# A change to a kernel

A Trainium2 kernel in raw Bass for eight cores. Each change is traced through the code before it is run; then its result is given, and at the end why.

## The inputs

From the reference program:

~~~python
D_MODEL = 1024
BATCH = 16
SEQ = 2048
DEPTH = 1
HEAD_DIM = 64
HEADS_PER_GROUP = 8
DILATED_GROUPS = ((128, 1), (512, 4), (2048, 16))
N_ATTN_HEADS = HEADS_PER_GROUP * len(DILATED_GROUPS)
ATTN_QKV_WIDTH = N_ATTN_HEADS * HEAD_DIM
ATTN_OUT_WIDTH = HEADS_PER_GROUP * HEAD_DIM
N_FOURIER_GROUPS = 4
FOURIER_GROUP_DIM = 128
FOURIER_WIDTH = N_FOURIER_GROUPS * FOURIER_GROUP_DIM
D_FF = 4 * D_MODEL
NUM_BUCKETS = 32
REL_MAX_DISTANCE = 1024
Q_OFF = 0
K_OFF = Q_OFF + ATTN_QKV_WIDTH
V_OFF = K_OFF + ATTN_QKV_WIDTH
F_OFF = V_OFF + ATTN_QKV_WIDTH
GA_OFF = F_OFF + FOURIER_WIDTH
GF_OFF = GA_OFF + D_MODEL
IN_WIDTH = GF_OFF + D_MODEL
DEEPNORM_ALPHA = (2 * DEPTH) ** 0.25
DEEPNORM_BETA = (8 * DEPTH) ** -0.25
LN_EPS = 1e-5
NEG_INF = -1e30
def setup_inputs(seed: int = 0) -> dict:
    key = jax.random.key(seed)
    ks = jax.random.split(key, 16)
    f32 = jnp.float32
    nrm = lambda k, shape, scale: jax.random.normal(k, shape, f32) * scale
    return {
        "x": nrm(ks[0], (BATCH, SEQ, D_MODEL), 1.0),
        "rel_bias": nrm(ks[1], (NUM_BUCKETS, N_ATTN_HEADS), 0.1),
        "w_in": nrm(ks[2], (DEPTH, D_MODEL, IN_WIDTH), D_MODEL ** -0.5),
        "w_fourier_out": nrm(ks[3], (DEPTH, FOURIER_WIDTH, D_MODEL), DEEPNORM_BETA * FOURIER_WIDTH ** -0.5),
        "w_attn_out": nrm(ks[4], (DEPTH, ATTN_OUT_WIDTH, D_MODEL), DEEPNORM_BETA * ATTN_OUT_WIDTH ** -0.5),
        "w_out": nrm(ks[5], (DEPTH, D_MODEL, D_MODEL), DEEPNORM_BETA * D_MODEL ** -0.5),
        "ln1_g": 1.0 + nrm(ks[6], (DEPTH, D_MODEL), 0.02),
        "ln1_b": nrm(ks[7], (DEPTH, D_MODEL), 0.02),
        "w_up": nrm(ks[8], (DEPTH, D_MODEL, D_FF), D_MODEL ** -0.5),
        "b_up": nrm(ks[9], (DEPTH, D_FF), 0.02),
        "w_down": nrm(ks[10], (DEPTH, D_FF, D_MODEL), DEEPNORM_BETA * D_FF ** -0.5),
        "b_down": nrm(ks[11], (DEPTH, D_MODEL), 0.02),
        "ln2_g": 1.0 + nrm(ks[12], (DEPTH, D_MODEL), 0.02),
        "ln2_b": nrm(ks[13], (DEPTH, D_MODEL), 0.02),
    }
~~~

## The kernel

This version passes the check below. Parts that the changes do not touch are left out, as marked.

~~~python
import numpy as np
import ml_dtypes
import concourse.bass as bass
import concourse.mybir as mybir
from concourse.bass_utils import run_bass_kernel_spmd
F32 = mybir.dt.float32
BF16 = mybir.dt.bfloat16
AF = mybir.ActivationFunctionType
ALU = mybir.AluOpType
NCORES = 8
S = 2048
D = 1024
# ... lines 13 to 29 left out
    __slots__ = ("eng", "fn", "deps", "dma", "sem", "val", "signal", "idx")
class KB:
# ... lines 32 to 42 left out
    def op(self, eng, fn, reads=(), writes=(), dma=False, is_out=False, after=()):
        o = Op()
        o.eng, o.fn, o.dma, o.signal, o.idx = eng, fn, dma, False, self.n
# ... lines 46 to 91 left out
    def emit(self):
# ... lines 93 to 126 left out
        with nc.Block() as block:
            @block.sync
            def _(eng):
                run("sp", eng)
            @block.scalar
            def _(eng):
                run("act", eng)
            @block.vector
            def _(eng):
                run("dve", eng)
            @block.gpsimd
            def _(eng):
                run("pool", eng)
            @block.tensor
            def _(eng):
                run("pe", eng)
class Mem:
# ... lines 144 to 146 left out
    def at(self, name, start, nbytes, nres=1):
# ... lines 148 to 167 left out
    def free(self, *names):
        for nm in names:
            hit = [reg for reg in self.regions if reg[4] == nm and reg[3]]
            assert len(hit) == 1, nm
            hit[0][3] = False
    def view(self, off, dtype, shape, parts=128, p0=0):
# ... lines 174 to 197 left out
def build(debug=None, nseq=NSEQ):
    nc = bass.Bass("TRN2", target_bir_lowering=False)
    kb = KB(nc)
    mem = Mem(nc)
# ... lines 202 to 215 left out
    dft_d = din("dft", [2, 2, 128, 8, 512], BF16)
    c1024_d = din("c1024", [1, S], BF16)
# ... lines 218 to 221 left out
    vecb_d = din("vecb", [128, 5, D])
# ... lines 223 to 228 left out
    bank_free = list(range(8))
    def next_bank():
        i = bank_free.pop(0)
        return banks[i], bres[i]
    def bfree(br):
        i = bres.index(br)
        assert i not in bank_free
        bank_free.append(i)
    cur = [0]
    def const(name, dtype, shape, nres=1):
# ... lines 239 to 247 left out
    alt, alt_r = const("alt", BF16, [2])
    wfc, wfc_r = const("wfc", BF16, [8, 516], nres=8)
# ... lines 250 to 254 left out
    def place(s, name, dtype, shape, off, parts=128, nres=1):
        n = 1
        for s_ in shape:
            n *= s_
        nb = n * (4 if dtype == F32 else 2)
        assert off + nb <= TOT, name
        a = BASE + (off if s % 2 == 0 else TOT - off - nb)
        return mem.view(a, dtype, shape, parts), mem.at(name, a, nb, nres)
    def dma(eng, out, in_, reads=(), writes=(), is_out=False, after=()):
        return kb.op(eng, lambda e: e.dma_start(out=out, in_=in_), reads, writes, dma=True, is_out=is_out, after=after)
# ... lines 265 to 271 left out
    def evac_copy(out, in_, reads, writes, scale=None, eng=None):
        if eng is None:
            eng = ("act", "dve")[evac_rr[0] % 2]
            evac_rr[0] += 1
        if eng == "act":
            if scale is None:
                return kb.op("act", lambda e: e.activation(out=out, in_=in_, func=AF.Copy), reads, writes)
            return kb.op("act", lambda e: e.activation(out=out, in_=in_, func=AF.Copy, scale=scale), reads, writes)
        if scale is None:
            return kb.op("dve", lambda e: e.tensor_copy(out=out, in_=in_), reads, writes)
        return kb.op("dve", lambda e: e.tensor_scalar(out=out, in0=in_, scalar1=scale, scalar2=None, op0=ALU.mult),
                     reads, writes)
    def mm(out, lhsT, rhs, start, stop, reads, writes, skip=False):
        if skip:
            return kb.op("pe", lambda e: e.matmul(out, lhsT, rhs, start=start, stop=stop, skip_group_check=True),
                         reads, writes)
        return kb.op("pe", lambda e: e.matmul(out, lhsT, rhs, start=start, stop=stop), reads, writes)
    class Ring:
        def __init__(self, n, nbuf, load):
            self.n, self.nbuf, self.load, self.nxt = n, nbuf, load, 0
        def need(self, k):
            lim = min(self.n - 1, k + self.nbuf - 1)
            while self.nxt <= lim:
                self.load(self.nxt, self.nxt % self.nbuf)
                self.nxt += 1
# ... lines 297 to 305 left out
    def emit_scratch_casts(n):
        for _ in range(n):
# ... lines 308 to 310 left out
    den_s = nc.dram_tensor("den_s", [1, 2 * S], F32).ap()
    rden_s = nc.dram_tensor("rden_s", [1, 2 * S], F32).ap()
    den_sr = [Res("den_s")]
    rden_sr = [Res("rden_s")]
    class _Stop(Exception):
        pass
# ... lines 317 to 323 stand in the diff
        q = Seq()
        q.xT, q.xT_r = place(s, "xT", BF16, [8, S], 0, nres=5)
        q.wv, q.wv_r = place(s, "wv", BF16, [2, 8, 512], 32768, nres=2)
        q.wqk, q.wqk_r = place(s, "wqk", BF16, [2, 2, 8, 128], 65536, nres=2)
        q.tab, q.tab_r = place(s, "tab", BF16, [3, 1024], 73728, nres=3)
# ... lines 329 to 335 stand in the diff
        q.wv_ring = Ring(3, 2, lambda k, b: dma("pool", q.wv[:, b], wv_d[k], after=q.gate, writes=[q.wv_r[b]]))
        q.tab_ring = Ring(12, 3, load_tab)
        q.jobs = [lambda: q.wv_ring.load(0, 0), lambda: load_x(0, 0, 256, [q.xT_r[0]]),
                  lambda: load_x(0, 256, 512, [q.xT_r[4]]), lambda: load_x(1, 0, 512, [q.xT_r[1]]),
                  lambda: q.wqk_ring.load(0, 0), lambda: load_x(2, 0, 512, [q.xT_r[2]]),
                  lambda: load_x(3, 0, 512, [q.xT_r[3]]), lambda: q.tab_ring.load(0, 0),
# ... lines 342 to 348 left out
    if True:
        def run_seq(s):
            q_ = nxt_q.pop(s)
            xT, xT_r = q_.xT, q_.xT_r
            wv, wv_r, wv_ring = q_.wv, q_.wv_r, q_.wv_ring
            wqk, wqk_r, wqk_ring = q_.wqk, q_.wqk_r, q_.wqk_ring
# ... lines 355 to 363 stand in the diff
            def wfc_steps():
                kb.op("dve", lambda e: e.memset(wfc[:, :, 260:516:64], 0.0), writes=wfc_r)
                for dc in range(8):
                    bk, br = next_bank()
                    for j in range(4):
                        mm(bk[:, j * 128:(j + 1) * 128], wft[:, j, dc * 128:(dc + 1) * 128],
                           ccsc[:, 0:128], j == 0, True, wft_r + ccsc_r, [br], skip=True)
                        if j == 3:
                            def ev(bk=bk, br=br, dc=dc):
                                v = bk[:, :].rearrange("p (j n) -> p j n", j=4)
                                evac_copy(wfc[:, dc, 0:256].rearrange("p (j n) -> p j n", j=4),
                                          v[:, :, 0:64], [br], [wfc_r[dc]], eng="act")
                                evac_copy(wfc[:, dc, 256:260].unsqueeze(2), v[:, :, 64:65], [br], [wfc_r[dc]],
                                          eng="act")
                                evac_copy(wfc[:, dc, 260:516].rearrange("p (j n) -> p j n", j=4)[:, :, 1:64],
                                          v[:, :, 65:128], [br], [wfc_r[dc]], eng="act")
                                bfree(br)
                            late.append(ev)
                        yield
            late = []
# ... lines 384 to 386 left out
            def v_chunk_steps(g, d, nkc, c, eng):
                seg, kc = c // nkc, c % nkc
                t0 = (128 * kc) * d + seg
                if len(bank_free) < 2:
                    run_late()
                bk, br = next_bank()
                for dc in range(8):
                    if d == 1:
                        lhsT = xT[:, dc, t0:t0 + 128]
                        xres = [xT_r[0 if t0 < 256 else 4]] if t0 < 512 else [xT_r[t0 // 512]]
                    elif d == 4:
                        lhsT = xT[:, dc, t0:t0 + 509:4]
                        xres = xr_of(kc)
                    else:
                        lhsT = xT[:, dc, seg:S:16]
                        xres = xT_r
# ... lines 403 to 410 stand in the diff
                        else:
                            late.append(ev)
                    yield
            qk, qk_r = place(s, "qk", BF16, [2, 2, S], 132864, nres=4)
            def proj_block(k, which, tq, eng):
                d = GROUPS[pairs[k][1]][1]
                wb = k % 2
                if len(bank_free) < 2:
                    run_late()
                bk, br = next_bank()
                for dc in range(8):
                    mm(bk[:, :], wqk[:, wb, which, dc, :], xT[:, dc, tq * 512:(tq + 1) * 512],
                       dc == 0, dc == 7, xr_of(tq) + [wqk_r[wb]], [br])
                    if dc == 7:
                        dst = qk[:, wb, which, :].rearrange("p (r l) -> p r l", r=d)[
                            :, :, tq * 512 // d:(tq + 1) * 512 // d]
                        src = bk[:, :].rearrange("p (m r) -> p r m", r=d)
                        def ev(dst=dst, src=src, bk=bk, br=br, which=which):
                            evac_copy(dst, src, [br], [qk_r[wb * 2 + which]],
                                      scale=(0.125 if which == 0 else None), eng=eng)
                            bfree(br)
                        if eng is None:
                            ev()
                        else:
                            late.append(ev)
                    yield
            def run_late():
# ... lines 438 to 444 stand in the diff
                        pass
                    run_late()
                for t2 in ((), (0, 1), (2,), (3,))[tq]:
                    for which in range(2):
                        for _ in proj_block(0, which, t2, None):
                            pass
            if s == 0:
# ... lines 452 to 458 stand in the diff
            acc0, acc0_r = place(s, "acc0", F32, [2, S], 149248, parts=65, nres=2)
# ... lines 460 to 472 stand in the diff
            def norm_dma(pp_):
                acc, acc_r = accs[pp_ % 2]
                dma("sp", den_s, acc[64:65, :, :].rearrange("o e t -> o (e t)"), reads=acc_r, writes=den_sr)
                dma("sp", rd, den_s.rearrange("o (p j) -> (o p) j", j=32), reads=den_sr, writes=rd_r)
            def norm_rec():
                kb.op("dve", lambda e: e.reciprocal(out=rd, in_=rd), rd_r, rd_r)
                dma("sp", rden_s.rearrange("o (p j) -> (o p) j", j=32), rd, reads=rd_r, writes=rden_sr)
                dma("sp", rbc.rearrange("p e t -> p (e t)"), rden_s.to_broadcast([64, 2 * S]), reads=rden_sr, writes=rbc_r)
# ... lines 481 to 493 stand in the diff
                wqk_ring.need(k)
                for which in range(2):
                    for tq in range(4):
                        for _ in proj_block(k, which, tq, eng):
                            yield
            def v_steps(g, eng=None):
                d = GROUPS[g][1]
                wv_ring.need(g)
                ones_col(g)
# ... lines 503 to 508 stand in the diff
                        yield
# ... lines 510 to 530 stand in the diff
                        kT = qk[b0:b0 + 64, wb, 1, :]
                        qkres = [qk_r[wb * 2], qk_r[wb * 2 + 1]]
                        visits = []
                        for c in range(16):
                            seg, kc = c // nkc, c % nkc
                            qa, qb = max(0, 128 * kc - 64), min(L, 128 * kc + 192)
# ... lines 537 to 541 left out
                            visits.append((c, seg * L + qa, qb - qa, j0, bank_i, bcol))
# ... lines 543 to 575 left out
                        for (c, q0, w, j0, bank_i, bcol) in visits:
                            pos = q0
                            while pos < q0 + w:
                                ot = pos // 512
                                end = min(q0 + w, (ot + 1) * 512)
                                pieces.append((bank_i, c, ot, pos, end, bcol + pos - q0))
                                total[ot] += 1
                                pos = end
                        queue = []
                        cur = [0, 0, None]
                        def emit_pv(bi, pb, pend):
                            for pc in pieces:
                                if pc[0] == bi:
                                    queue.append(pc + (pb,))
                            while cur[0] < 4:
                                ot = cur[0]
                                ready = [pc for pc in queue if pc[2] == ot]
                                if not ready:
                                    break
                                for pc in ready:
                                    queue.remove(pc)
                                    (b_, c, o_, pos, end, pcol, pb_) = pc
                                    if cur[2] is None:
                                        if not bank_free:
# ... lines 600 to 625 stand in the diff
                                pend.append(merge)
                                cur[0] += 1
                                cur[1], cur[2] = 0, None
                        return nb, emit_qk, emit_exp, emit_pv
                    heads = [make_head(0), make_head(1)]
                    items = [(hd, bi) for bi in range(heads[0][0]) for hd in heads]
                    def qk_pair(ii):
                        gens = [it[0][1](it[1]) for it in items[ii:ii + 2]]
# ... lines 634 to 636 left out
                                    gens.remove(gn)
                    qk_pair(0)
                    dense = dense_for(pair_i)
                    per = NDENSE[pair_i] // len(items)
# ... lines 641 to 648 stand in the diff
                        pb = pt_cnt[0] % 5
                        pt_cnt[0] += 1
                        it[0][2](it[1], pb)
                        for fn in late:
                            fn()
                        late.clear()
                        for mfn in pend:
                            mfn()
# ... lines 657 to 669 stand in the diff
                            next(dense, None)
                        if last is not None:
                            last[0][0][3](last[0][1], last[1], pend)
                        last = (it, pb)
                    for _ in dense:
                        pass
                    for fn in late:
                        fn()
                    late.clear()
                    last[0][0][3](last[0][1], last[1], pend)
                    for mfn in pend:
                        mfn()
                    if s == 0 and pair_i == 3:
# ... lines 683 to 770 stand in the diff
                    evac_copy(psb[:, sb_, :], pb[m][0][:, :], [pb[m][1]], [psb_r[sb_]], eng="act")
                    bfree(pb[m][1])
                for m in range(2):
                    sb_ = 2 * kt + m
# ... lines 775 to 802 stand in the diff
            wout, wout_r = place(s, "wout", BF16, [8, D], 151552)
            wup, wup_r = place(s, "wup", BF16, [2, 8, 512], 102400, nres=2)
            dma("sp", wout, wout_s, reads=wout_sr, writes=wout_r)
# ... lines 806 to 826 stand in the diff
            def ln_fin(sb):
                kb.op("dve", lambda e: e.bn_aggr(
                    out=st[:, sb, 12:14], in_=st[:, sb, 0:12].rearrange("p (a b) -> p a b", a=2)),
                    [st_r[sb]], [st_r[sb]])
                kb.op("dve", lambda e: e.tensor_scalar(
                    out=st[:, sb, 13:14], in0=st[:, sb, 13:14], scalar1=EPS, scalar2=None, op0=ALU.add),
# ... lines 833 to 836 left out
            def nbias(sb):
                kb.op("dve", lambda e: e.scalar_tensor_tensor(
                    out=st[:, sb, 15:16], in0=st[:, sb, 12:13], scalar=-1.0, in1=st[:, sb, 14:15],
                    op0=ALU.mult, op1=ALU.mult), [st_r[sb]], [st_r[sb]])
# ... lines 841 to 892 left out
            def ln2_norm(tq, sub, w):
# ... lines 894 to 907 left out
                kb.op("pool", lambda e: e.tensor_tensor(
                    out=R[:, w:1024], in0=R[:, w:1024], in1=vecb[:, VG2, w:1024], op=ALU.mult),
                    [Rr[0], vecb_r[VG2]], Rr)
                kb.op("pool", lambda e: e.tensor_tensor(
                    out=R[:, w:1024], in0=R[:, w:1024], in1=vecb[:, VB2, w:1024], op=ALU.add),
                    [Rr[0], vecb_r[VB2]], Rr)
                stores.append((lambda dst, srcap, rs: lambda: dma("sp", dst, srcap, reads=rs, is_out=True))(
                    out_d[s, tok, :], R[:, :], Rr))
            for dc in range(8):
                wg_ring.need(dc)
                emit_scratch_casts(1)
# ... lines 919 to 928 stand in the diff
                        bk, br = next_bank()
                        for kc in range(8):
                            mm(bk[:, :], wgt[:, af, kc, :], xT[:, kc, cs], kc == 0, kc == 7,
                               xr_of(tq) + [wgt_r[af]], [br])
                        kb.op("act", (lambda bk, gbuf, af: lambda e: e.activation(
# ... lines 934 to 943 stand in the diff
                    bfree(bra)
# ... lines 945 to 951 stand in the diff
                    bfree(brf)
                    kb.op("dve", (lambda gbuf, dc, cs: lambda e: e.tensor_tensor(
                        out=mergedT[:, dc, cs], in0=t12[:, 0, :], in1=t12[:, 1, :], op=ALU.add))(gbuf, dc, cs),
                        [t12_r[0], t12_r[1]], [mergedT_r[dc if dc < 7 else 7 + tq]])
# ... lines 956 to 959 left out
            if debug is not None and debug[0] == "mergedT" and s == 0:
                finish_debug(mergedT, mergedT_r)
            mem.free("xT", "attnT", "reft", "wao", "wfo", "wgB", "gts", "t12")
# ... lines 963 to 970 stand in the diff
            wdx = []
            VC, VG2, VB2 = range(3)
            def load_vecb():
                for q in range(3):
                    dma("sp", vecb[:, q], vecb_d[:, 2 + q, :], writes=[vecb_r[q]])
                kb.op("dve", lambda e: e.scalar_tensor_tensor(
                    out=vecb[:, VC], in0=vb1, scalar=ALPHA, in1=vecb[:, VC], op0=ALU.mult, op1=ALU.add),
                    vb1_r + [vecb_r[VC]], [vecb_r[VC]])
            def up_fg(tq, fg):
                k = tq * 8 + fg
                wup_ring.need(k)
# ... lines 982 to 1118 left out
def host_inputs(x, rel_bias, w_in, w_fourier_out, w_attn_out, w_out, ln1_g, ln1_b, w_up, b_up, w_down, b_down,
# ... lines 1120 to 1122 left out
    Q, K_, V_, F_, GA, GF = 0, 1536, 3072, 4608, 5120, 6144
    def tile_w(w):
        return np.ascontiguousarray(w.reshape(8, 128, -1).transpose(1, 0, 2))
    wqk = np.stack([np.stack([tile_w(w_in[:, Q + 128 * p:Q + 128 * (p + 1)]),
# ... lines 1127 to 1131 left out
    wfr = np.asarray(w_fourier_out, f32)[0].reshape(4, 128, D)
# ... lines 1133 to 1140 left out
    wdn = np.ascontiguousarray(wd.reshape(4, 8, 128, 2, 512).transpose(3, 0, 2, 1, 4)).reshape(8, 128, 8, 512)
    rb = np.asarray(rel_bias, f32)
    i = np.arange(128)[:, None]
    j = np.arange(256)[None, :]
    rel = i - j + 64
# ... lines 1146 to 1152 stand in the diff
            t_ = np.where(valid, rb[bk, 8 * g + 2 * pp_ + e2], f32(NEG))
            if d == 16:
                tab[k, :, 128 * e2:128 * e2 + 128] = t_[:, 64:192]
            else:
                tab[k, :, 512 * e2:512 * e2 + 512] = np.tile(t_, (1, 2))
    n = np.arange(S, dtype=np.int64)
    ang = 2.0 * np.pi * ((n[:, None] * n[None, :]) % S).astype(np.float64) / S
    cs = np.stack([np.cos(ang), np.sin(ang)]) / np.sqrt(S)
    c1024 = np.ascontiguousarray(cs[0, S // 2:S // 2 + 1, :]).astype(ml_dtypes.bfloat16)
    dft = cs[:, :S // 2, :S // 2].reshape(2, 8, 128, 2, 512).transpose(3, 0, 2, 1, 4)
    alt = np.repeat(cs[0, :128, S // 2:S // 2 + 1], 2, axis=1).astype(ml_dtypes.bfloat16)
    dft = np.ascontiguousarray(dft).astype(ml_dtypes.bfloat16)
# ... lines 1165 to 1169 left out
    def pp(v):
# ... lines 1171 to 1199 left out
~~~

## The check

Each version is built for the chip and then run in the instruction-level simulator with its race detector on. The run must end, and the outputs must be finite and agree with the reference within bounds. A version can fail by a data race, a semaphore race, a deadlock, NaN or inf, wrong values, a read of memory that it has not written, or a refusal by the build. The simulator fills memory that was never written with NaN and refuses most reads of bytes that still belong to an earlier tile.

## Change 1, to the kernel above

~~~diff
--- before.py
+++ after.py
@@ -317,7 +317,8 @@
     def finish_debug(ap, rs):
         dma("sp", dbg_d, ap, reads=rs, is_out=True)
         raise _Stop()
-    pair_order = [4 * g + pp for pp in range(4) for g in range(3)]
+    pairs = [(pp, g) for pp in range(4) for g in ((0, 1, 2) if pp < 3 else (2, 1, 0))]
+    pair_order = [4 * g + pp for pp, g in pairs]
     class Seq:
         pass
     def prefetch(s):
@@ -329,7 +330,7 @@
         def load_x(tq, h0, h1, res):
             dma("pool", q.xT[:, :, tq * 512 + h0:tq * 512 + h1], xt_d[s, tq][:, :, h0:h1], after=q.gate, writes=res)
         def load_tab(k, b):
-            n = 256 if k % 3 == 2 else 1024
+            n = 256 if pairs[k][1] == 2 else 1024
             dma("pool", q.tab[:, b, 0:n], tab_d[k][:, 0:n], after=q.gate, writes=[q.tab_r[b]])
         q.wqk_ring = Ring(12, 2, lambda k, b: dma("pool", q.wqk[:, b], wqk_d[pair_order[k]].rearrange(
             "a p c n -> p a c n"), after=q.gate, writes=[q.wqk_r[b]]))
@@ -355,9 +356,9 @@
             tab, tab_r, tab_ring = q_.tab, q_.tab_r, q_.tab_ring
             def xr_of(tq):
                 return [xT_r[0], xT_r[4]] if tq == 0 else [xT_r[tq]]
-            V, V_r = place(s, "V", BF16, [3, 16, 8, 65], 82944, nres=3)
-            def ones_col(g, V=V, V_r=V_r):
-                kb.op("dve", lambda e: e.memset(V[:, g, :, :, 64:65], 1.0), writes=[V_r[g]])
+            Vs = [place(s, "V%d" % g, BF16, [16, 8, 65], 82944 + 16640 * g) for g in range(3)]
+            def ones_col(g):
+                kb.op("dve", lambda e: e.memset(Vs[g][0][:, :, :, 64:65], 1.0), writes=Vs[g][1])
             ones_col(0)
             if s == 0:
                 wft, wft_r = place(s, "wft", BF16, [4, D], 49152)
@@ -403,8 +404,8 @@
                     mm(bk[:, :], lhsT, wv[:, g % 2, dc, :], dc == 0, dc == 7, xres + [wv_r[g % 2]], [br])
                     if dc == 7:
                         def ev(bk=bk, br=br):
-                            evac_copy(V[:, g, c, :, 0:64], bk[:, :].rearrange("p (h e) -> p h e", h=8), [br],
-                                      [V_r[g]], eng=eng)
+                            evac_copy(Vs[g][0][:, c, :, 0:64], bk[:, :].rearrange("p (h e) -> p h e", h=8), [br],
+                                      Vs[g][1], eng=eng)
                             bfree(br)
                         if eng is None:
                             ev()
@@ -438,7 +439,6 @@
                 for fn in late:
                     fn()
                 late.clear()
-            pairs = [(pp, g) for pp in range(4) for g in range(3)]
             for tq in range(4):
                 for c in range(4 * tq, 4 * tq + 4):
                     for _ in v_chunk_steps(0, 1, 16, c, "act" if (s > 0 and tq < 3) else None):
@@ -452,7 +452,7 @@
                 dma("pool", wft, wft_d, writes=wft_r)
             tab_ring.need(0)
             def tab_exp(k):
-                n = 256 if k % 3 == 2 else 1024
+                n = 256 if pairs[k][1] == 2 else 1024
                 kb.op("act", lambda e: e.activation(out=tab[:, k % 3, 0:n], in_=tab[:, k % 3, 0:n], func=AF.Exp),
                       [tab_r[k % 3]], [tab_r[k % 3]])
             tab_exp(0)
@@ -460,13 +460,13 @@
             acc1_r = []
             acc1 = None
             PTa, PTa_r = place(s, "PT", BF16, [3, 512], 79872, nres=3)
-            PTb, PTb_r = place(s, "PT2", BF16, [2, 512], 198528, nres=2)
+            PTb, PTb_r = place(s, "PT2", BF16, [2, 512], 198656, nres=2)
             PTs = [PTa[:, 0], PTa[:, 1], PTa[:, 2], PTb[:, 0], PTb[:, 1]]
             PT_r = PTa_r + PTb_r
             rbc, rbc_r = place(s, "rbc", F32, [2, S], 165632, parts=64)
             rd, rd_r = place(s, "rd", F32, [32], 182016)
             if s > 0:
-                attn_t = place(s, "attnT", BF16, [4, S], 49152, nres=4)
+                attn_t = place(s, "attnT", BF16, [4, S], 49152, nres=7)
             else:
                 attn_t = None
             accs = [(acc0, acc0_r), None]
@@ -481,13 +481,12 @@
             def norm_mul(pp_, part=None):
                 acc, acc_r = accs[pp_ % 2]
                 attnT, attnT_r = attn_t
-                for e2 in range(2):
-                    for tq in ((0, 1), (2, 3))[part % 2] if part is not None and part // 2 == e2 else (
-                            range(4) if part is None else ()):
+                for tq in range(4) if part is None else (part,):
+                    for e2 in range(2):
                         cs = slice(tq * 512, (tq + 1) * 512)
                         kb.op("dve", (lambda cs, e2: lambda e: e.tensor_tensor(
                             out=attnT[64 * e2:64 * e2 + 64, pp_, cs], in0=acc[0:64, e2, cs], in1=rbc[:, e2, cs],
-                            op=ALU.mult))(cs, e2), [acc_r[e2]] + rbc_r, [attnT_r[pp_]])
+                            op=ALU.mult))(cs, e2), [acc_r[e2]] + rbc_r, [attnT_r[pp_ if pp_ < 3 else 3 + tq]])
             pt_cnt = [0]
             pending_norm = None
             def proj_steps(k, eng=None):
@@ -503,6 +502,46 @@
                 for c in range(16):
                     for _ in v_chunk_steps(g, d, S // d // 128, c, eng):
                         yield
+            H = S // 2
+            def fold(c):
+                b = c % 2
+                lo = 1 if c == 0 else 0
+                x0 = xT[:, :, 128 * c + lo:128 * c + 128]
+                x1 = xT[:, :, S - 128 * c - lo:S - 128 * c - 128:-1]
+                for eo, op in ((0, ALU.add), (1, ALU.subtract)):
+                    kb.op("dve", (lambda b, lo, x0, x1, eo, op: lambda e: e.tensor_tensor(
+                        out=xeo[:, b, eo, :, lo:128], in0=x0, in1=x1, op=op))(b, lo, x0, x1, eo, op),
+                        xT_r, [xeo_r[b]])
+                if c == 0:
+                    kb.op("dve", lambda e: e.tensor_copy(out=xeo[:, 0, 0, :, 0:1], in_=xT[:, :, 0:1]), xT_r, [xeo_r[0]])
+                    kb.op("dve", lambda e: e.memset(xeo[:, 0, 1, :, 0:1], 0.0), (), [xeo_r[0]])
+            def ab_steps():
+                for c in range(8):
+                    for eo, n0, n1 in ((0, 0, 260), (1, 260, 516)):
+                        if len(bank_free) < 2:
+                            run_late()
+                        bk, br = next_bank()
+                        for dc in range(8):
+                            mm(bk[:, 0:n1 - n0], xeo[:, c % 2, eo, dc, :], wfc[:, dc, n0:n1], dc == 0, dc == 7,
+                               [xeo_r[c % 2], wfc_r[dc]], [br])
+                            if dc == 7:
+                                def ev(bk=bk, br=br, c=c, eo=eo, n0=n0, n1=n1):
+                                    evac_copy(AB[:, c, n0:n1], bk[:, 0:n1 - n0], [br], [AB_r[2 * c + eo]], eng="act")
+                                    bfree(br)
+                                    if eo == 1 and c + 2 < 8:
+                                        fold(c + 2)
+                                late.append(ev)
+                            yield
+                bk, br = next_bank()
+                a1024, a1024_r = fx["a1024"]
+                for dc in range(8):
+                    mm(bk[0:1, 0:260], xT[:, dc, H:H + 1], wfc[:, dc, 0:260], dc == 0, dc == 7, xT_r + [wfc_r[dc]], [br])
+                    if dc == 7:
+                        def ev2(bk=bk, br=br):
+                            evac_copy(a1024, bk[0:1, 0:260], [br], a1024_r, eng="act")
+                            bfree(br)
+                        late.append(ev2)
+                    yield
             def dense_for(k):
                 if k < 2:
                     for _ in v_steps(k + 1, "act"):
@@ -510,21 +549,25 @@
                 if k + 1 < len(pairs):
                     for _ in proj_steps(k + 1, "act"):
                         yield
+                if k == 11:
+                    for _ in ab_steps():
+                        yield
                 if s == 0 and k in (2, 3):
                     for _ in range(16):
                         next(wfc_gen, None)
                         yield
             wfc_gen = wfc_steps() if s == 0 else iter(())
-            dftb, dftb_r = place(s, "dftb", BF16, [2, 8, 512], 182144, nres=2)
-            dft_ring = Ring(4, 2, lambda k, b: dma("sp", dftb[:, b], dft_d[k // 2, k % 2], writes=[dftb_r[b]]))
-            NDENSE = [192, 192] + [80 if s == 0 else 64] * 2 + [64] * 7 + [0]
+            fx = {}
+            NDENSE = [192, 192] + [80 if s == 0 else 64] * 2 + [64] * 7 + [144]
+            AB, AB_r = place(s, "AB", BF16, [8, 516], 182144, nres=16)
+            xeo, xeo_r = place(s, "xeo", BF16, [2, 2, 8, 128], 190400, nres=2)
             for pair_i, (pp, g) in enumerate(pairs):
                 if True:
                     win, d = GROUPS[g]
                     L = S // d
                     nkc = L // 128
                     wb = pair_i % 2
-                    def make_head(e2, g=g, d=d, L=L, nkc=nkc, pp=pp, wb=wb, ts=pair_i % 3):
+                    def make_head(e2, g=g, d=d, L=L, nkc=nkc, pp=pp, wb=wb, ts=pair_i % 3, fresh=pair_i % 3 == 0):
                         hg = 2 * pp + e2
                         b0 = 64 * e2
                         qT = qk[b0:b0 + 64, wb, 0, :]
@@ -600,26 +643,26 @@
                                             run_late()
                                         cur[2] = next_bank()
                                     ob, obr = cur[2]
-                                    mm(ob[0:65, pos - ot * 512:end - ot * 512], V[:, g, c, hg, :],
+                                    mm(ob[0:65, pos - ot * 512:end - ot * 512], Vs[g][0][:, c, hg, :],
                                        PTs[pb_][:, pcol:pcol + end - pos],
-                                       cur[1] == 0, False, [V_r[g], PT_r[pb_]], [obr], skip=True)
+                                       cur[1] == 0, False, Vs[g][1] + [PT_r[pb_]], [obr], skip=True)
                                     cur[1] += 1
                                 if cur[1] < total[ot]:
                                     break
                                 ob, obr = cur[2]
                                 def merge(ot=ot, ob=ob, obr=obr):
                                     acc, acc_r = accs[pp % 2]
+                                    src = ob[0:65, :]
                                     if g == 0:
                                         av = acc[:, e2, ot * 512:(ot + 1) * 512]
-                                        kb.op("dve", lambda e: e.tensor_copy(out=av, in_=ob[0:65, :]),
-                                              [obr], [acc_r[e2]])
                                     elif g == 1:
                                         av = acc[:, e2, ot:S:4]
-                                        kb.op("dve", lambda e: e.tensor_tensor(out=av, in0=ob[0:65, :], in1=av, op=ALU.add),
-                                              [obr, acc_r[e2]], [acc_r[e2]])
                                     else:
                                         av = acc[:, e2, :].rearrange("p (n r) -> p r n", r=16)[:, 4 * ot:4 * ot + 4, :]
-                                        src = ob[0:65, :].rearrange("p (j n) -> p j n", j=4)
+                                        src = src.rearrange("p (j n) -> p j n", j=4)
+                                    if fresh:
+                                        kb.op("dve", lambda e: e.tensor_copy(out=av, in_=src), [obr], [acc_r[e2]])
+                                    else:
                                         kb.op("dve", lambda e: e.tensor_tensor(out=av, in0=src, in1=av, op=ALU.add),
                                               [obr, acc_r[e2]], [acc_r[e2]])
                                     bfree(obr)
@@ -641,8 +684,20 @@
                     if pair_i >= 1:
                         emit_scratch_casts(1)
                     tab_ring.need(pair_i)
+                    if pair_i == 10:
+                        mem.free("V2")
+                        fx["dft0"] = place(s, "dft0", BF16, [2, 8, 512], 116224, nres=2)
                     if pair_i == 11:
-                        dft_ring.need(0)
+                        mem.free("V1", "acc0")
+                        fx["dft1"] = place(s, "dft1", BF16, [2, 8, 512], 99584, nres=2)
+                        c1024, c1024_r = place(s, "c1024", BF16, [S], 149248, parts=1)
+                        a1024, a1024_r = place(s, "a1024", BF16, [260], 153344, parts=1)
+                        fx["a1024"] = (a1024, a1024_r)
+                        dma("sp", c1024, c1024_d, writes=c1024_r)
+                    if pair_i >= 10:
+                        tb, tb_r = fx["dft%d" % (pair_i - 10)]
+                        for k in range(2):
+                            dma("sp", tb[:, k], dft_d[pair_i - 10, k], writes=[tb_r[k]])
                     pend = []
                     last = None
                     for ii, it in enumerate(items):
@@ -657,13 +712,14 @@
                         pend = []
                         if ii == 4 and pair_i + 1 < len(pairs):
                             tab_exp(pair_i + 1)
-                        if pending_norm is not None and g == 1:
-                            if ii == 1:
-                                norm_rec()
-                            if 9 <= ii < 13:
-                                norm_mul(pending_norm, ii - 9)
-                            if ii == 12:
+                        if pending_norm is not None and pair_i % 3 == 0 and ii == len(items) - 2:
+                            norm_rec()
+                        if pending_norm is not None and pair_i % 3 == 1 and ii >= len(items) - 4:
+                            norm_mul(pending_norm, ii - len(items) + 4)
+                            if ii == len(items) - 1:
                                 pending_norm = None
+                        if pair_i == 10 and ii in (8, 10):
+                            fold((ii - 8) // 2)
                         if ii % 2 == 0 and ii + 2 < len(items):
                             qk_pair(ii + 2)
                         for _ in range(per):
@@ -683,88 +739,64 @@
                         for _ in wfc_gen:
                             pass
                         mem.free("wft")
-                        attn_t = place(s, "attnT", BF16, [4, S], 49152, nres=4)
+                        attn_t = place(s, "attnT", BF16, [4, S], 49152, nres=7)
                     if pair_i == 2:
                         mem.free("wv")
                         accs[1] = place(s, "acc1", F32, [2, S], 32768, parts=65, nres=2)
-                if g == 2:
+                if pair_i % 3 == 2:
                     norm_dma(pp)
                     pending_norm = pp
-            mem.free("wqk", "tab", "PT", "PT2", "V", "qk", "acc0")
+            mem.free("wqk", "tab", "PT", "PT2", "V0", "qk")
             attnT, attnT_r = attn_t
             wao, wao_r = place(s, "wao", BF16, [4, D], 65536)
             wfo, wfo_r = place(s, "wfo", BF16, [4, D], 73728)
             dma("pool", wao, wao_d, writes=wao_r)
             dma("pool", wfo, wfo_d, writes=wfo_r)
-            H = S // 2
-            xeo, xeo_r = place(s, "xeo", BF16, [3, 2, 8, 128], 149248, nres=3)
-            AB, AB_r = place(s, "AB", BF16, [8, 516], 102400, nres=16)
-            c1024, c1024_r = place(s, "c1024", BF16, [S], 110656, parts=1)
-            a1024, a1024_r = place(s, "a1024", BF16, [260], 114752, parts=1)
             psb, psb_r = place(s, "psb", F32, [4, 512], 132864, nres=4)
-            nyq, nyq_r = place(s, "nyq", BF16, [S], 141056, parts=4)
-            dma("sp", c1024, c1024_d, writes=c1024_r)
-            def fold(c):
-                b = c % 3
-                lo = 1 if c == 0 else 0
-                x0 = xT[:, :, 128 * c + lo:128 * c + 128]
-                x1 = xT[:, :, S - 128 * c - lo:S - 128 * c - 128:-1]
-                for eo, op in ((0, ALU.add), (1, ALU.subtract)):
-                    kb.op("dve", (lambda b, lo, x0, x1, eo, op: lambda e: e.tensor_tensor(
-                        out=xeo[:, b, eo, :, lo:128], in0=x0, in1=x1, op=op))(b, lo, x0, x1, eo, op),
-                        xT_r, [xeo_r[b]])
-                if c == 0:
-                    kb.op("dve", lambda e: e.tensor_copy(out=xeo[:, 0, 0, :, 0:1], in_=xT[:, :, 0:1]), xT_r, [xeo_r[0]])
-                    kb.op("dve", lambda e: e.memset(xeo[:, 0, 1, :, 0:1], 0.0), (), [xeo_r[0]])
-            fold(0)
-            fold(1)
-            bk, br = next_bank()
-            for dc in range(8):
-                mm(bk[0:1, 0:260], xT[:, dc, H:H + 1], wfc[:, dc, 0:260], dc == 0, dc == 7, xT_r + [wfc_r[dc]], [br])
-            evac_copy(a1024, bk[0:1, 0:260], [br], a1024_r, eng="act")
-            bfree(br)
-            for c in range(8):
-                if c + 2 < 8:
-                    fold(c + 2)
-                for eo, n0, n1 in ((0, 0, 260), (1, 260, 516)):
-                    bk, br = next_bank()
-                    for dc in range(8):
-                        mm(bk[:, 0:n1 - n0], xeo[:, c % 3, eo, dc, :], wfc[:, dc, n0:n1], dc == 0, dc == 7,
-                           [xeo_r[c % 3], wfc_r[dc]], [br])
-                    evac_copy(AB[:, c, n0:n1], bk[:, 0:n1 - n0], [br], [AB_r[2 * c + eo]], eng="act")
-                    bfree(br)
-            norm_rec()
+            nyq, nyq_r = place(s, "nyq", BF16, [S], 141056, parts=4, nres=2)
+            reft, reft_r = place(s, "reft", BF16, [4, S], 81920, nres=8)
             AEr = AB_r[0::2]
             AOr = AB_r[1::2]
             msl = ((0, 128), (128, 256), (256, 260))
             for kt in range(2):
                 k0 = kt * 512
                 pb = [next_bank() for _ in range(3)]
-                dft_ring.need(2 * kt)
+                dftb, dftb_r = fx["dft%d" % kt]
                 for c in range(8):
                     for m in range(3):
                         a, z = msl[m]
                         mm(pb[m][0][0:z - a, :], AB[:, c, a:z], dftb[:, 0, c, :], c == 0, False,
-                           AEr + [dftb_r[0]], [pb[m][1]])
+                           [AEr[c], dftb_r[0]], [pb[m][1]])
                 for m in range(3):
                     a, z = msl[m]
                     mm(pb[m][0][0:z - a, :], a1024[0:1, a:z], c1024[0:1, k0:k0 + 512], False, True,
                        a1024_r + c1024_r, [pb[m][1]])
                 if kt == 0:
-                    norm_mul(pending_norm)
-                    mem.free("acc1", "rbc", "rd")
-                    reft, reft_r = place(s, "reft", BF16, [4, S], 32768, nres=4)
+                    bkh, brh = next_bank()
+                    for c in range(9):
+                        for m in range(3):
+                            a, z = msl[m]
+                            if c < 8:
+                                mm(bkh[0:z - a, m:m + 1], AB[:, c, a:z], alt[:, 0:1], c == 0 and m == 0, False,
+                                   [AEr[c]] + alt_r, [brh], skip=True)
+                            else:
+                                mm(bkh[0:z - a, m:m + 1], a1024[0:1, a:z], c1024[0:1, H:H + 1], False, True,
+                                   a1024_r + c1024_r, [brh], skip=True)
+                    evac_copy(nyq[:, H:H + 1], bkh[0:4, 2:3], [brh], [nyq_r[1]], eng="act")
+                    for ch in range(4):
+                        evac_copy(reft[:, ch, H:H + 1], bkh[:, ch % 2:ch % 2 + 1], [brh], [reft_r[2 * ch + 1]], eng="act")
+                    bfree(brh)
+                    norm_rec()
                 qb = [next_bank() for _ in range(2)]
-                dft_ring.need(2 * kt + 1)
                 for c in range(8):
                     for m in range(2):
                         mm(qb[m][0][:, :], AB[:, c, 260 + 128 * m:388 + 128 * m], dftb[:, 1, c, :], c == 0, c == 7,
-                           AOr + [dftb_r[1]], [qb[m][1]])
+                           [AOr[c], dftb_r[1]], [qb[m][1]])
                 bk, br = pb[2]
                 lo = 1 if kt == 0 else 0
                 mir = slice(S - k0 - lo, S - k0 - 512, -1)
-                evac_copy(nyq[:, k0:k0 + 512], bk[0:4, :], [br], nyq_r, eng="act")
-                evac_copy(nyq[:, mir], bk[0:4, lo:512], [br], nyq_r, eng="act")
+                evac_copy(nyq[:, k0:k0 + 512], bk[0:4, :], [br], [nyq_r[kt]], eng="act")
+                evac_copy(nyq[:, mir], bk[0:4, lo:512], [br], [nyq_r[kt]], eng="act")
                 bfree(br)
                 for m in range(2):
                     sb_ = 2 * kt + m
@@ -775,28 +807,19 @@
                     for (ch, sgn, sgm) in ((m, ALU.add, ALU.subtract), (2 + m, ALU.subtract, ALU.add)):
                         kb.op("dve", (lambda ch, sgn, sb_, m, k0, qb: lambda e: e.tensor_tensor(
                             out=reft[:, ch, k0:k0 + 512], in0=psb[:, sb_, :], in1=qb[m][0][:, :], op=sgn))(
-                            ch, sgn, sb_, m, k0, qb), [psb_r[sb_], qb[m][1]], [reft_r[ch]])
+                            ch, sgn, sb_, m, k0, qb), [psb_r[sb_], qb[m][1]], [reft_r[2 * ch + kt]])
                         kb.op("dve", (lambda ch, sgm, sb_, m, mir, lo, qb: lambda e: e.tensor_tensor(
                             out=reft[:, ch, mir], in0=psb[:, sb_, lo:512], in1=qb[m][0][:, lo:512], op=sgm))(
-                            ch, sgm, sb_, m, mir, lo, qb), [psb_r[sb_], qb[m][1]], [reft_r[ch]])
+                            ch, sgm, sb_, m, mir, lo, qb), [psb_r[sb_], qb[m][1]], [reft_r[2 * ch + kt]])
                     bfree(qb[m][1])
-            bk, br = next_bank()
-            for c in range(9):
-                for m in range(3):
-                    a, z = msl[m]
-                    if c < 8:
-                        mm(bk[0:z - a, m:m + 1], AB[:, c, a:z], alt[:, 0:1], c == 0 and m == 0, False,
-                           AEr + alt_r, [br], skip=True)
-                    else:
-                        mm(bk[0:z - a, m:m + 1], a1024[0:1, a:z], c1024[0:1, H:H + 1], False, True,
-                           a1024_r + c1024_r, [br], skip=True)
-            evac_copy(nyq[:, H:H + 1], bk[0:4, 2:3], [br], nyq_r, eng="act")
-            for ch in range(4):
-                evac_copy(reft[:, ch, H:H + 1], bk[:, ch % 2:ch % 2 + 1], [br], [reft_r[ch]], eng="act")
-            bfree(br)
-            for m in range(2):
-                dma("sp", reft[0:128:64, 2 + m, :], nyq[2 * m:2 * m + 2, :], reads=nyq_r, writes=[reft_r[2 + m]])
-            mem.free("xeo", "AB", "c1024", "a1024", "psb", "nyq", "dftb")
+                for m in range(2):
+                    for cs in ((slice(0, 512), slice(S - 511, S)) if kt == 0 else (slice(512, S - 511),)):
+                        dma("sp", reft[0:128:64, 2 + m, cs], nyq[2 * m:2 * m + 2, cs], reads=[nyq_r[kt]],
+                            writes=[reft_r[4 + 2 * m + kt]])
+                if kt == 0:
+                    norm_mul(pending_norm)
+                    mem.free("acc1", "rbc", "rd")
+            mem.free("xeo", "AB", "c1024", "a1024", "psb", "nyq", "dft0", "dft1")
             if debug is not None and debug[0] == "reft" and s == 0:
                 finish_debug(reft, reft_r)
             mergedT, mergedT_r = place(s, "mergedT", BF16, [8, S], 167936, nres=11)
@@ -806,21 +829,24 @@
             wup_ring = Ring(32, 2, lambda k, b: dma("sp", wup[:, b], wup_s[k % 8], reads=[wup_sr[k % 8]],
                                                     writes=[wup_r[b]]))
             wup_ring.need(0)
-            wgs = [place(s, "wgA", BF16, [2, 8, 128], 81920, nres=2), place(s, "wgB", BF16, [2, 8, 128], 86016, nres=2)]
-            gts, gts_r = place(s, "gts", BF16, [2, 2, 512], 90112, nres=4)
-            t12, t12_r = place(s, "t12", F32, [2, 512], 94208, nres=2)
+            wgs = [place(s, "wgA", BF16, [2, 8, 128], 145152, nres=2), place(s, "wgB", BF16, [2, 8, 128], 36864, nres=2)]
+            gts, gts_r = place(s, "gts", BF16, [2, 2, 512], 40960, nres=4)
+            t12, t12_r = place(s, "t12", F32, [2, 512], 45056, nres=2)
             vb1, vb1_r = place(s, "vb1", F32, [D], 98304)
             wg_ring = Ring(8, 2, lambda k, b: dma(
                 "pool", wgs[b][0], wg_d.rearrange("(a c) p k n -> c p a k n", a=2)[k], writes=wgs[b][1]))
             xr, xr_r = place(s, "xr", F32, [2, D], 126976, nres=2)
             hb, hb_r = place(s, "hb", BF16, [4, D], 118784, nres=4)
-            Rs = [place(s, "R0", F32, [4, D], 135168, nres=4)]
+            Rs = []
+            vg1, vg1_r = place(s, "vg1", F32, [D], 32768)
             def Rt(tq, sub):
                 a_, r_ = Rs[tq % 2]
                 return a_[:, sub, :], [r_[sub]]
             xr_ring = Ring(16, 2, lambda k, b: dma("sp", xr[:, b, :], x_d[s, k * 128:(k + 1) * 128, :],
                                                    writes=[xr_r[b]]))
             stores = []
+            xr_ring.need(0)
+            dma("sp", vg1, vecb_d[:, 0, :], writes=vg1_r)
             dma("sp", vb1, vecb_d[:, 1, :], writes=vb1_r)
             def ln_half(src, sb, half, rs):
                 kb.op("dve", lambda e: e.bn_stats(out=st[:, sb, half * 6:half * 6 + 6], in_=src), rs, [st_r[sb]])
@@ -919,10 +945,8 @@
                 wgt, wgt_r = wgs[dc % 2]
                 if dc == 7:
                     mem.free("wgA")
-                    vg1, vg1_r = place(s, "vg1", F32, [D], 81920)
-                    xr_ring.need(0)
-                    dma("sp", vg1, vecb_d[:, 0, :], writes=vg1_r)
-                for tq in range(4):
+                    Rs.append(place(s, "R0", F32, [4, D], 135168, nres=4))
+                def gates(tq):
                     cs = slice(tq * 512, (tq + 1) * 512)
                     gbuf = (dc * 4 + tq) % 2
                     for af in range(2):
@@ -934,10 +958,17 @@
                             out=gts[:, gbuf, af, :], in_=bk[:, :], func=AF.Sigmoid))(bk, gbuf, af),
                             [br], [gts_r[gbuf * 2 + af]])
                         bfree(br)
+                for tq in range(4):
+                    cs = slice(tq * 512, (tq + 1) * 512)
+                    gbuf = (dc * 4 + tq) % 2
+                    if dc > 0 or tq != 1:
+                        gates(tq)
+                    if dc == 0 and tq == 0:
+                        gates(1)
                     bka, bra = next_bank()
                     for hp in range(4):
                         mm(bka[:, :], wao[:, hp, dc * 128:(dc + 1) * 128], attnT[:, hp, cs], hp == 0, hp == 3,
-                           attnT_r + wao_r, [bra])
+                           attnT_r[0:3] + [attnT_r[3 + tq]] + wao_r, [bra])
                     kb.op("dve", (lambda bka, gbuf: lambda e: e.tensor_tensor(
                         out=t12[:, 0, :], in0=bka[:, :], in1=gts[:, gbuf, 0, :], op=ALU.mult))(bka, gbuf),
                         [bra, gts_r[gbuf * 2]], [t12_r[0]])
@@ -945,7 +976,7 @@
                     bkf, brf = next_bank()
                     for gq in range(4):
                         mm(bkf[:, :], wfo[:, gq, dc * 128:(dc + 1) * 128], reft[:, gq, cs], gq == 0, gq == 3,
-                           reft_r + wfo_r, [brf])
+                           reft_r[0::2] * (tq in (0, 3)) + reft_r[1::2] * (tq > 0) + wfo_r, [brf])
                     kb.op("dve", (lambda bkf, gbuf: lambda e: e.tensor_tensor(
                         out=t12[:, 1, :], in0=bkf[:, :], in1=gts[:, gbuf, 1, :], op=ALU.mult))(bkf, gbuf),
                         [brf, gts_r[gbuf * 2 + 1]], [t12_r[1]])
@@ -963,8 +994,8 @@
             Rs.append(place(s, "R1", F32, [4, D], 16384, nres=4))
             h1T, h1T_r = place(s, "h1T", BF16, [8, 512], 90112)
             rr, rr_r = place(s, "rr", F32, [2, 512], 86016, nres=2)
-            wdn, wdn_r = place(s, "wdn", BF16, [2, 8, 512], 65536, nres=2)
-            hidT, hidT_r = place(s, "hidT", BF16, [32, 512], 32768, nres=32)
+            wdn, wdn_r = place(s, "wdn", BF16, [2, 8, 512], 69632, nres=2)
+            hidT, hidT_r = place(s, "hidT", BF16, [32, 512], 36864, nres=32)
             vecb, vecb_r = place(s, "vecb", F32, [3, D], 4096, nres=3)
             wdn_ring = Ring(32 if s + 1 < nseq else 28, 2, lambda k, b: dma(
                 "sp", wdn[:, b], wdn_s[k % 8], reads=[wdn_sr[k % 8]], writes=[wdn_r[b]]))
@@ -1146,7 +1177,8 @@
     valid = np.abs(rel) <= 64
     tab = np.zeros((12, 128, 1024), f32)
     for k in range(12):
-        pp_, g = k // 3, k % 3
+        pp_ = k // 3
+        g = k % 3 if pp_ < 3 else 2 - k % 3
         d = GROUPS[g][1]
         bk = t5_buckets(rel * d)
         for e2 in range(2):
~~~

### Trace

1. Hunks in order.
- `pairs` moves up; pp=3 runs g as 2,1,0; `load_tab`, `tab_exp` and host `tab` follow.
- `V` splits into V0, V1, V2.
- PT2 moves to 198656; attnT gets 7 resources; `norm_mul` parts become tq.
- `fold`, `ab_steps`, `AB`, `xeo` (2 buffers) move into attention; NDENSE[11]=144.
- `merge` copies when `fresh`.
- dft0, dft1, c1024, a1024 are placed at pairs 10 and 11; norm timing changes.
- The Nyquist block moves into kt==0; nyq, reft get per-kt resources; reft moves to 81920.
- wgA, wgB, gts, t12, vg1, R0, wdn, hidT move; `gates` is hoisted.

2. Pair order. Pairs 9, 10, 11 are (3,2), (3,1), (3,0); host `g = 2 - k % 3` gives 2,1,0 and `pair_order` gives 11,7,3. V2 is last read in pair 9 and freed at 10; V1 is last read in 10 and freed at 11. `fresh` holds at pair 9, whose rearranged view covers all of acc over ot 0..3. acc0 (pp=2) is last read by `norm_mul` in pair 10, before its free. Consistent.

3. Placement against live regions, in bytes.
- V2 is 116224..132864; dft0 takes 116224..132608. V1 is 99584..116224; dft1 takes 99584..115968.
- AB 182144+8256=190400; xeo +8192=198592; PT2 198656..200704, 128 bytes above the old end; TOT is left out, but mergedT at 167936+32768 also ends at 200704.
- c1024 149248..153344 and a1024 lie in the freed acc0.
- reft 81920..98304 covers PT and V0, freed. vb1 starts at 98304.
- wgA 145152..149248 follows nyq's end; R0 135168..151552 is placed after `mem.free("wgA")`, and wout starts at 151552.
- wgB, gts, t12, vg1 occupy 32768..49152, the freed acc1. hidT 36864..69632, wdn 69632..86016, rr from 86016. vg1 stays below hidT.
No live overlap appears. The body of `Mem.at`, which inherits dependencies, is left out.

4. xeo ring of two. `fold(0)`, `fold(1)` are emitted in pair 10 at ii 8 and 10; the item count is left out. `fold(c + 2)` is emitted from the late `ev` of (c, eo=1) and must precede the matmuls of c+2. After the yield at (c,1,7), the next c+2 matmul is 17 steps later (16 for c+1, then the first). `per` = 144 // len(items); the old code used ii up to 12, so with 13 or more items `per` is at most 11, and `late` is flushed every ii. So the fold is emitted in time. ab_steps has 128+8=136 yields; 16 items × 9 = 144 covers them. With more items, a remainder drains in `for _ in dense` without flushing `late`, other than `run_late()` at fewer than two free banks; that matters only for a remainder over 16 steps including a fold, which the constant 144 argues against. `fx["a1024"]` is set before the generator reaches it. wfc is complete after pair 3.

5. Norm timing. `norm_dma(pp)` at pairs 2,5,8,11; `norm_rec` in pairs 3,6,9; `norm_mul` in the last four items of 4,7,10. For s==0 attn_t is placed after pair 3, before pair 4. Pair 6 overwrites acc0 after pair 4 read it, tracked by `acc_r`. For pp=3, `norm_rec` then `norm_mul(pending_norm)` run at kt==0, writing `attnT_r[3 + tq]`, which the wao matmul lists. Closed.

6. PSUM banks at kt==0: pb takes 3, bkh 1 (freed), qb 2: six at most. The bkh evacuations all run on act. `start` only on the first matmul, with disjoint columns per m, is the idiom the Trainium skill page "PSUM — Partial Sum Buffer" gives; that first matmul spans 128 partitions. Fine.

7. reft columns. kt=0 writes 0:512 and `mir` 2047..1537, resource `2*ch`. kt=1 writes 512:1024 and `slice(1536, 1024, -1)` = 1536..1025, resource `2*ch+1`; column 1024 also uses `2*ch+1`. Reads: tq=0 even only; tq=1 (512:1024) odd; tq=2 (1024:1536) odd; tq=3 (1536:2048) both. All matched.

8. Nyquist DMAs. kt=0: `slice(0,512)` and `slice(1537,2048)` read `nyq_r[0]`, both written in kt=0. kt=1: `slice(512,1537)` reads `nyq_r[1]`, which covers 512..1023, 1024 and 1025..1536. Writes use `reft_r[4 + 2*m + kt]` = 2(2+m)+kt, after the DVE writes. Question: the two kt=0 DMAs share one resource and queue; if the tracker kept only the last writer and skipped same-queue edges, a reader would wait only for the second, and the Trainium skill page "DMA: Bandwidth & Descriptors" states that completion is not FIFO per issuing engine. Both declare the same write resource, a write-after-write edge; the lines handling it in `op` are left out.

9. Closures. `gates(tq)` binds `bk, gbuf, af` through a lambda call; `mm` evaluates APs at once; `dc`, `wgt` are read at call time. At dc=0: gates(0) uses gbuf 0, gates(1) gbuf 1, tq=1 skips, tq=2 rewrites gbuf 0 after tq=0's reads. `c1024` is local to `run_seq`. The new `for k in range(2)` and `for cs in` rebind loop names, but `dma` captures its arguments; `Rs` is filled at dc==7, and its users in left-out lines 956..959 follow. `ev` in `proj_block` uses its own `wb`.

10. Hoisted `xr_ring.need(0)`: xr 126976..135168 overlaps dft0 and psb, both freed before the placement; hb and wup likewise overlap freed dft0/dft1. `wup_ring.need(0)` writes 102400.. over dft1, ordered through inheritance. Removed waits: the AEr list narrows to `AEr[c]`, exactly the columns 0:260 of chunk c read; AOr[c] covers 260:516. Sequence s=1 mirrors addresses: its prefetched xT, wv, wqk, tab lie within the top 79872 bytes, offsets 120832.., gated by left-out lines; the moved late buffers (vg1, hidT, wdn) all lie below 86016. The frees of vg1 and others stay by name.

11. Weighing. No printed line gives a certain fault. The riskiest new accesses are the `fold(c + 2)` write into a two-buffer xeo, closed by the per-item `late` flush and `[xeo_r[c % 2], wfc_r[dc]]`, and the paired DMAs of step 8. A data race is the residual possibility. The forecast is a pass.

Verdict before the run: it passes the check (chance of passing: 72 in 100).

### Result

The version failed with a data race.

~~~text
RaceCondition: Single-core race (core 0)
WRITE(pool) without proper synchronization with prior op WRITE(pool) that updates d_10 to 32, but this WRITE only waited on d_10 >= 16. The prior op is SDMA packets on HWDGE queue of SP (qSPDynamicHW) engines 0,1 (#26 on engine 0).
The two writes touch different bytes of one aligned 4-byte SBUF block, which the hardware read-modify-writes as a unit.
Prior Instruction I-271 :  SP DMACopy out=[dt.bfloat16@pool_set+51537:[[6807552, 2], [1, 511]]] in=[dt.bfloat16@pool_set+77009:[[106368, 2], [1, 511]]] queue=qSPDynamicHW mode=Copy oob_is_err=True cce_op=AluOpType.bypass single_packet=False ant_dge_precooked=False  update:S[d_10]+=16
Current Instruction I-9031 : DVE TensorTensor out=[dt.bfloat16@pool_set+51536:[[106368, 128], [-1, 512]]] in=[dt.float32@pool_set+36712:[[53184, 128], [1, 512]], dt.float32@bank4_set:[[512, 128], [1, 512]]] op=AluOpType.add  update:S[s_dve]++1
~~~

## Trying a fix

The message reports two writes of one aligned 4-byte block. I-271 is the `kt == 0` Nyquist DMA of `slice(S - 511, S)`: 511 bf16 columns of `reft` from column 1537, at element 51537. I-9031 is the `kt == 1` mirror add, which steps down from column 1536, at element 51536. Columns 1536 and 1537 share a block. The DMA writes `reft_r[4 + 2*m]`, the add `reft_r[2*ch + 1]`, so nothing makes the DVE wait for d_10 to reach 32. The split by `kt` at an odd column set this off; step 8 compared columns only. The `kt == 1` DMA ends in that block too. A repair must start the early DMA on a block boundary. Moving the split to 1538 avoids making the DVE wait on a DMA, as a shared resource would.

~~~diff
--- before.py
+++ after.py
@@ -814,6 +814,6 @@
                     bfree(qb[m][1])
                 for m in range(2):
-                    for cs in ((slice(0, 512), slice(S - 511, S)) if kt == 0 else (slice(512, S - 511),)):
-                        dma("sp", reft[0:128:64, 2 + m, cs], nyq[2 * m:2 * m + 2, cs], reads=[nyq_r[kt]],
+                    for cs in ((slice(0, 512), slice(S - 510, S)) if kt == 0 else (slice(512, S - 510),)):
+                        dma("sp", reft[0:128:64, 2 + m, cs], nyq[2 * m:2 * m + 2, cs], reads=nyq_r[0:kt + 1],
                             writes=[reft_r[4 + 2 * m + kt]])
                 if kt == 0:
~~~

The early DMAs write columns 0..511 and 1538..2047, the late one 512..1537, all on even boundaries. Column 1537 of `nyq` is covered by the added read. Its earlier DVE write in `reft` comes before the `kt == 1` adds in the same queue, on which the late DMA waits, and tq=3 reads both resources. The residual risks are that the detector wants a direct edge for column 1537, and a fault hidden behind this first one in the later phases. Chance of passing: 77 in 100.

The patched version passed the check.

The run confirms that cutting at column 1538 removes the reported race, and neither feared fault showed; the patched version was not run on a chip. The patch cures the fault without making a DVE add wait for a DMA. It gives up only the early transfer of column 1537, which tq=3, its reader, awaits with both halves anyway. So "A repair must start the early DMA on a block boundary" was too strict: adding `reft_r[2 * ch]` to the kt=1 mirror add's writes would order the two writes with the cut left at 1537, at the price of that wait. That form was not run.

## Why change 1 failed

The deciding rule comes from the message: a DMA write and an engine write, unordered, to different bytes of one aligned 4-byte SBUF block count as a race. Before change 1, one whole-row DMA for each m ran after both kt passes under the single resource `reft_r[2 + m]`, which the DVE writes of that channel also named.

Chip harm is unsettled. The Trainium skill page "SBUF — State Buffer" measured DMAs writing exactly the intended bytes at bf16 addresses 2 bytes past a word boundary. A read-modify-write by a lone writer would leave the same bytes, so this does not contradict the message.

The trace in hindsight. Steps 7 and 8 held both ranges: kt=1 writes "1536..1025, resource `2*ch+1`", and the kt=0 DMA covers "`slice(1537,2048)`". Step 7 closed with "All matched" after comparing only reads with writes. Both steps took disjoint columns to need no ordering. Converting the odd boundary to bytes would have shown the shared word.

Step 8 questioned the two kt=0 DMAs that share one resource instead. The patched version keeps that pairing and passed, so the checker does not object to it. Step 11 ranked the xeo ring first, and the patch leaves it untouched. The byte counts in steps 3 and 10 recount correctly, except that the "120832.." of step 10 takes `TOT`, which is left out, as 200704. Step 3's "covers PT and V0" is loose: `reft` at 81920..98304 overlaps only the end of PT (79872..82944) and most of V0 (82944..99584), both freed, so nothing follows from it.

To carry over. When the resource of an SBUF buffer with elements narrower than 4 bytes is split by column range, convert each cut to bytes. Where a cut falls inside an aligned 4-byte word and one side is written by a DMA and the other by an engine, check that something orders the two writes.
